# A change to a kernel

A Trainium2 kernel in Tile. Each change is traced through the code before it is run; then its result is given, and at the end why.

## The inputs

From the reference program:

~~~python
D_MODEL = 1024
BATCH = 1
SEQ = 1024
DEPTH = 1
CTX_LEN = 256
GRID_W = 64
CHUNK = 64
EPS = 1e-6
GLA_HEADS = 4
GLA_DK = 64
GLA_DV = 128
GLA_INNER = GLA_HEADS * GLA_DV
GLA_RANK = 16
GLA_GATE_NORM = 16.0
SSD_HEADS = 8
SSD_P = 64
SSD_N = 64
SSD_GROUPS = 2
SSD_INNER = SSD_HEADS * SSD_P
SSD_CONV_DIM = SSD_INNER + 2 * SSD_GROUPS * SSD_N
CONV_K = 3
D_MIX = GLA_INNER + SSD_INNER
D_FF = -(-8 * D_MODEL // (3 * 256)) * 256
PROJ_SIZES = (GLA_HEADS * GLA_DK, GLA_HEADS * GLA_DK, GLA_INNER, GLA_INNER, 2 * GLA_RANK,
              SSD_INNER, SSD_CONV_DIM, 2 * SSD_HEADS)
D_IN_PROJ = sum(PROJ_SIZES)
PROJ_SPLITS = tuple(int(s) for s in np.cumsum(PROJ_SIZES)[:-1])
kernel_name = "hybrid_gla_ssd_prefix_dit_layer"
~~~

The reference program's inputs, by name, type and shape:

~~~text
x: float32 [1, 1024, 1024]
c: float32 [1, 1024]
ctx: float32 [1, 256, 1024]
c_ctx: float32 [1024]
w_mod: float32 [1, 1024, 6144]
b_mod: float32 [1, 6144]
norm_mix_pre: float32 [1, 1024]
norm_mix_post: float32 [1, 1024]
norm_ffn_pre: float32 [1, 1024]
norm_ffn_post: float32 [1, 1024]
w_in: float32 [1, 1024, 2864]
conv_w: float32 [1, 3, 3, 768]
conv_b: float32 [1, 768]
gla_wg_f: float32 [1, 16, 256]
gla_bg_f: float32 [1, 256]
gla_wg_b: float32 [1, 16, 256]
gla_bg_b: float32 [1, 256]
gla_norm: float32 [1, 128]
a_log_f: float32 [1, 8]
a_log_b: float32 [1, 8]
dt_bias_f: float32 [1, 8]
dt_bias_b: float32 [1, 8]
d_skip: float32 [1, 8]
ssd_norm: float32 [1, 512]
w_out: float32 [1, 1024, 1024]
w_gate: float32 [1, 1024, 2816]
w_up: float32 [1, 1024, 2816]
w_down: float32 [1, 2816, 1024]
~~~

## The kernel

This version passes the check below. Parts that the changes do not touch are left out, as marked.

~~~python
from contextlib import ExitStack
import concourse.bass as bass
import concourse.tile as tile
from concourse import mybir
from concourse.masks import make_identity
from concourse._compat import with_exitstack
F16 = mybir.dt.float16
F32 = mybir.dt.float32
I32 = mybir.dt.int32
U8 = mybir.dt.uint8
AF = mybir.ActivationFunctionType
ALU = mybir.AluOpType
MUL, ADD, SUB = ALU.mult, ALU.add, ALU.subtract
P = 128
D = 1024
KT = D // P
T = 1024
# ... lines 18 to 20 left out
NCH = NC_CTX + NL
# ... lines 22 to 44 left out
):
    nc = tc.nc
    V, S, G, PE = nc.vector, nc.scalar, nc.gpsimd, nc.tensor
# ... lines 48 to 56 left out
    ar = ctx.enter_context(tc.tile_pool(name="ar", bufs=1, side="right"))
# ... lines 58 to 64 left out
    def psum(shape=(P, 512), dtype=F32, name="ps"):
        return pp.tile(list(shape), dtype, tag="ps", bufs=6, name=name)
# ... lines 67 to 71 left out
    G.tensor_copy(ident16, ident)
    ones = cons.tile([P, P], F32, name="ones")
    G.memset(ones, 1.0)
    ones16 = cons.tile([P, 1], F16, name="ones16")
    G.tensor_copy(ones16, ones[:, 0:1])
    xi = tmp0.tile([P, 64], I32, name="xi")
    xj = tmp0.tile([P, 64], I32, name="xj")
    G.iota(xi, [[1, 64]], base=0, channel_multiplier=0)
    G.iota(xj, [[0, 64]], base=0, channel_multiplier=1)
# ... lines 81 to 88 left out
    G.iota(xp, [[0, 1]], base=0, channel_multiplier=1)
# ... lines 90 to 115 left out
    def level_masks():
        xi = ssd.tile([P, P], I32, tag="dk", bufs=2, name="xi2")
        xj = ssd.tile([P, P], I32, tag="dk", bufs=2, name="xj2")
        G.iota(xi, [[1, P]], base=0, channel_multiplier=0)
        G.iota(xj, [[0, P]], base=0, channel_multiplier=1)
        V.tensor_tensor(xi, xi, xj, ALU.bitwise_xor)
        for li in range(7):
# ... lines 123 to 126 left out
            for i, (d, x, a) in enumerate(((0, 0, 1), (1, 0, 0), (0, 1, 0), (1, 1, 1))):
                G.tensor_tensor(lvm[:, li, d, x].rearrange("p (n l) -> p n l", l=lv),
# ... lines 129 to 145 left out
    PE.transpose(pt[:, :16], vsc, ident[:16, :16])
    tc.keep_in_program_order(S.activation(sc32[:, :, 0:2].rearrange("p k s -> p s k"),
                                          pt[:, :16].rearrange("p (s k) -> p s k", s=2), AF.Silu))
    V.tensor_copy(sc, sc32[:, :, 0])
    tc.keep_in_program_order(S.preload_act_table_set(LN_EXP))
    def vc(nm, i, n=1):
        return vcol[:, col[nm] + i:col[nm] + i + n]
    def vec_cols():
        pt = psum()
        PE.transpose(pt[:, :nrow], vs1[:nrow, :], ident[:nrow, :nrow])
        V.tensor_copy(vcol, pt[:, :nrow])
        pt = psum()
        PE.transpose(pt[:, :54], vs2, ident[:54, :54])
# ... lines 159 to 166 left out
        S.activation(y, ss, AF.Ln, scale=inv_n, bias=epsc)
        V.tensor_scalar(v, ss, inv_n, EPS, MUL, ADD)
        S.activation(y, y, AF.Exp, scale=-0.5)
# ... lines 170 to 184 left out
    def mm3(ps, lh, ll, rh, rl, start, stop, on=False):
        PE.matmul(ps, lh, rh, start=start, stop=False, skip_group_check=on)
        PE.matmul(ps, lh, rl, start=False, stop=False, skip_group_check=on)
        PE.matmul(ps, ll, rh, start=False, stop=stop, skip_group_check=on)
# ... lines 189 to 210 left out
    class Feeder:
        def __init__(self):
            self.todo, self.ready, self.cur, self.done, self.owed = [], [], None, set(), 0.0
        def add(self, name, load, work):
            self.todo.append((name, load, work))
        def _preload(self):
            if self.todo and not self.ready:
                name, load, work = self.todo.pop(0)
                self.ready.append((name, work(load())))
# ... lines 220 to 275 left out
    def mod_mm(j, piece):
        wm = wms.pop((j, piece))
        ps = psum_f()
        for kk in range(2):
            for q in range(4):
                PE.matmul(ps[32 * q:32 * q + 32, :256], sc32[:, 4 * kk + q, :], wm[:, 4 * kk + q, :],
                          start=(kk == 0), stop=(kk == 1))
        mr = tmp0.tile([P, 256], F32, tag="mr", bufs=2, name="mr")
        tc.keep_in_program_order(S.copy(mr, ps[:, :256]))
        pms[j, piece] = mr
    def mod_fin(j, piece):
        mr = pms.pop((j, piece))
        ps = psum_f()
        for i in range(2):
            PE.matmul(ps[:, 2 * i:2 * i + 2], mr[:, i * P:(i + 1) * P], sel, start=True, stop=True)
# ... lines 291 to 303 left out
    def norm_x(xts, dve=()):
        n = len(xts)
        ss = sm.tile([P, n], F32, tag="ssx", name="ssx")
        for i, xt in enumerate(xts):
# ... lines 308 to 310 left out
            else:
                tc.keep_in_program_order(S.activation(jk, xt, AF.Square, accum_out=ss[:, i:i + 1]))
# ... lines 313 to 323 left out
    for nm, ap, n in (("bm", b_mod[0], 48), ("gp", norm_mix_pre[0], 8),
                      ("gf", norm_ffn_pre[0], 8), ("cb", conv_b[0], 6), ("bgf", gla_bg_f[0], 2),
                      ("bgb", gla_bg_b[0], 2), ("sn", ssd_norm[0], 4), ("gn", gla_norm[0], 1)):
        vq.append(lambda nm=nm, ap=ap, n=n: nc.sync.dma_start(vs1[col[nm]:col[nm] + n, :], rows(ap)))
    vq.append(lambda: nc.sync.dma_start(vs2, conv_w[0].rearrange("a b (m p) -> (a b m) p", p=P)))
# ... lines 329 to 341 left out
    xT = [ar.tile([P, T], F32, tag="oS" if k < 4 else "oG", bufs=4, name=f"xT{k}") for k in range(KT)]
    def x_T(k, g, pool):
        ps = pool()
        for i in range(4):
            t = 2 + 4 * g + i
            PE.transpose(ps[:, i * P:(i + 1) * P], xl[t][:, k * P:(k + 1) * P], ident)
        (V.tensor_copy if k % 2 else S.copy)(xT[k][:, g * 512:g * 512 + 512], ps)
    def norms(ts, dve=()):
        norm_x([xl[t] for t in ts], dve)
    norms((2, 3), (1,))
    norms((4, 5), (1,))
    norms((6, 7), (1,))
    norms((8, 9), (1,))
    for k in range(KT):
        x_T(k, 0, psum)
    x_T(0, 1, psum)
    x_T(1, 1, psum)
    mod_mm(0, 1)
    vec_cols()
    mod_mm(0, 0)
    mod_fin(0, 1)
    mod_fin(0, 0)
    wx = {}
    accs = {(m, i): psum(name=f"cx{m}_{i}") for m in (4, 5, 0) for i in range(2)}
    def proj0(k, ms, halves=(0, 1)):
        for m in ms:
            for i in halves:
                o = slice(i * 512, i * 512 + 512)
                mm3(accs[m, i], wx[m][:, 0, k, :], wx[m][:, 1, k, :], hl[k][:, 0, o], hl[k][:, 1, o],
                    k == 0, k == KT - 1)
    def split_x(k, i, eng):
        o = slice(i * 512, i * 512 + 512)
        mod_split(hl[k][:, :, o], xT[k][:, o], k, 0, 512, eng)
    split_x(0, 0, V)
    wx[4] = split_w(wst[4], KT, P, "x4")
    split_x(0, 1, V)
    wx[5] = split_w(wst[5], KT, P, "x5")
    split_x(1, 0, G)
    wx[0] = split_w(wst[0], KT, P, "x0")
    split_x(1, 1, G)
    proj0(0, (4,))
    for k in range(2, KT):
        x_T(k, 1, psum_f)
    proj0(0, (5, 0))
    for j in range(4):
        if j < 2:
            mod_load(j + 2)
        if j == 2:
            xc_ = [load_x(0), load_x(1)]
            norm_x(xc_)
        for k in (2 * j, 2 * j + 1):
            for i in range(2):
                if j:
                    split_x(k, i, G if k % 2 else V)
        if j:
            proj0(2 * j, (4, 5, 0))
        if j < 3:
            for piece in (1, 0):
                mod_mm(j + 1, piece)
            proj0(2 * j + 1, (4,))
            for piece in (1, 0):
                mod_fin(j + 1, piece)
            proj0(2 * j + 1, (5, 0))
        else:
            proj0(2 * j + 1, (4, 5, 0))
    xin = {}
    for m in (4, 5, 0):
        xin[m] = ar.tile([P, T], F32, tag="oG", bufs=4, name=f"xin{m}")
        for i in range(2):
            tc.keep_in_program_order(S.activation(xin[m][:, i * 512:(i + 1) * 512], accs[m, i], AF.Copy, scale=INV))
    def conv_lat(m, w, i):
        if i == 0:
            xin[m] = ar.tile([P, T], F32, tag="oG", bufs=4, name=f"xin{m}")
        ps = proj_ch(w, *(LAT0, LAT1)[i], psum_f())
        S.activation(xin[m][:, i * 512:(i + 1) * 512], ps, AF.Copy, scale=INV)
    def taps(m, acc=None):
        if acc is None:
            acc = ar.tile([P, T], F32, tag="oS" if m == 4 else "oG", bufs=4, name=f"acc{m}")
        xr = xin[m].rearrange("p (r c) -> p r c", c=GW)
        acr = acc.rearrange("p (r c) -> p r c", c=GW)
        def tap(t9):
            cw = cwcol[:, t9 * 6 + m:t9 * 6 + m + 1]
            if t9 == 4:
                V.tensor_scalar(acc, xin[m], cw, None, MUL)
                return
            dr, dc = t9 // 3 - 1, t9 % 3 - 1
            r0, r1 = max(0, -dr), GR - max(0, dr)
            q0, q1 = max(0, -dc), GW - max(0, dc)
            V.scalar_tensor_tensor(acr[:, r0:r1, q0:q1], xr[:, r0 + dr:r1 + dr, q0 + dc:q1 + dc], cw,
                                   acr[:, r0:r1, q0:q1], MUL, ADD)
        return acc, [lambda t9=t9: tap(t9) for t9 in (4, 0, 1, 2, 3, 5, 6, 7, 8)]
    def conv_pe(m, n, dst):
        dg = dgs[:, n]
        for t9 in range(9):
            S.activation(dg[:, t9], ident, AF.Copy, scale=cwcol[:, t9 * 6 + m:t9 * 6 + m + 1])
        xr = xin[m].rearrange("p (r c) -> p r c", c=GW)
        for i in range(2):
            ps = psum()
            pr_ = ps.rearrange("p (r c) -> p r c", c=GW)
            for t9 in (4, 0, 1, 2, 3, 5, 6, 7, 8):
                dr, dc = t9 // 3 - 1, t9 % 3 - 1
                r0, r1 = max(8 * i, -dr), min(8 * i + 8, GR - max(0, dr))
                q0, q1 = max(0, -dc), GW - max(0, dc)
                PE.matmul(pr_[:, r0 - 8 * i:r1 - 8 * i, q0:q1], dg[:, t9], xr[:, r0 + dr:r1 + dr, q0 + dc:q1 + dc],
                          start=(t9 == 4), stop=(t9 == 8))
            pes.append((m, i, ps, dst))
    pes = []
    def conv_pe_silu(m):
        for m_, i, ps, dst in pes:
            if m_ == m:
                S.activation(dst[:, i * 512:i * 512 + 512], ps, AF.Silu, bias=vc("cb", m))
    xcs = {}
    def conv_ctx(m, w):
        xc = ssd.tile([P, TC], F32, tag="xc", bufs=2, name=f"xc{m}")
        ps = proj_ch(w, *CTX, psum_f())
        S.activation(xc, ps[:, :256], AF.Copy, scale=INV)
        xcs[m] = xc
    def taps_ctx(m):
        xc = xcs[m]
        ac = ssd.tile([P, TC], F32, tag="ac", bufs=2, name=f"ac{m}")
        V.tensor_scalar(ac, xc, cwcol[:, 24 + m:25 + m], None, MUL)
        V.scalar_tensor_tensor(ac[:, 1:], xc[:, :-1], cwcol[:, 18 + m:19 + m], ac[:, 1:], MUL, ADD)
        V.scalar_tensor_tensor(ac[:, :-1], xc[:, 1:], cwcol[:, 30 + m:31 + m], ac[:, :-1], MUL, ADD)
        return ac
    def conv_silu(m, acc, ac):
        dst = bmc if m == 4 else cmc if m == 5 else acc
        S.activation(dst, acc, AF.Silu, bias=vc("cb", m))
        if ac is not None:
            S.activation(ac, ac, AF.Silu, bias=vc("cb", m))
        return dst
    def conv_T(dst, ac, tok):
        for t0, t1 in ((0, 2), (2, 6), (6, 10)):
            ps = psum()
            for t in range(t0, t1):
                src = ac[:, t * P:(t + 1) * P] if t < 2 else dst[:, (t - 2) * P:(t - 1) * P]
                PE.transpose(ps[:, (t - t0) * P:(t - t0 + 1) * P], src, ident)
            S.copy(tok[:, t0:t1, :], ps[:, :(t1 - t0) * P].rearrange("p (t c) -> p t c", c=P))
    def decays():
        for t0, t1 in ((0, 8), (8, 10)):
            ps = psum((P, 1024), F16)
            for t in range(t0, t1):
                PE.transpose(ps[:96, (t - t0) * P:(t - t0 + 1) * P], lrt[:, t, :], ident16)
            S.copy(LRT[:, t0 * P:t1 * P], ps[:96, :(t1 - t0) * P])
        pcs = psum()
        pc = pcs[:, :480].rearrange("p (a d n h) -> p a d n h", a=3, d=2, h=8)
        for d, (i_nm, e_nm) in enumerate((("le", "gt"), ("ge", "lt"))):
            PE.matmul(pcs[:, 80 * d:80 * d + 80], tri[i_nm], av80[:, d], start=True, stop=True)
            PE.matmul(pcs[:, 160 + 80 * d:240 + 80 * d], tri[e_nm], av80[:, d], start=True, stop=True)
            PE.matmul(pcs[:, 320 + 80 * d:400 + 80 * d], ones, av80[:, d], start=True, stop=True)
        S.activation(ecum, pc[:, 0], AF.Exp)
        S.activation(wdec, pc[:, 1], AF.Exp)
        for g in range(2):
            hg = slice(4 * g, 4 * g + 4)
            S.activation(etg[0:64, g], pc[0:64, 2, 0, 0:9, hg], AF.Exp)
            S.activation(etg[64:128, g, 0:2], pc[64:128, 2, 1, 1::-1, hg], AF.Exp)
            S.activation(etg[64:128, g, 2:9], pc[64:128, 2, 1, 9:2:-1, hg], AF.Exp)
        V.tensor_tensor(wdec, wdec, dt, MUL)
    def decay_factors():
        pcc = psum()[:, :128].rearrange("p (d n g h) -> p d n g h", d=2, n=NL, g=2)
        for d in range(2):
            PE.matmul(pcc[:, d], tric[d], e1[:, d, NC_CTX:], start=True, stop=True)
        X = ssd.tile([P, NL, 2, 2, 2, 4], F32, tag="Eh", bufs=2, name="X")
        rX = ssd.tile([P, 64, 4], F32, tag="Eh", bufs=2, name="rX")
        A = ssd.tile([P, 64, 4, 4], F16, tag="ti", bufs=2, name="A")
        for d in range(2):
            V.tensor_copy(X[:, :, :, d, 0], pcc[:, d])
            V.tensor_tensor(X[:, :, :, d, 1], lnd[:, d].rearrange("p n (g h) -> p n g h", g=2), X[:, :, :, d, 0], SUB)
# ... lines 509 to 516 left out
        for n in range(NL):
            PE.transpose(pT[:, n * P:(n + 1) * P], a2[:, n], ident16)
        S.activation(Lw, pT, AF.Identity, scale=isG, bias=cF)
        for h in range(4):
            S.activation(Rr[:, :, h], pT.rearrange("p (n i) -> p n i", i=P), AF.Identity, scale=hF[h], bias=hG[h])
    def skip_factors():
# ... lines 523 to 525 left out
        for n in range(NL):
            PE.matmul(pcb[:, n], pr[:, n * P:(n + 1) * P], gind, start=True, stop=True)
        for g in range(2):
            hg = slice(4 * g, 4 * g + 4)
            V.tensor_tensor(dco[:, :, hg], dt[:, 1, NC_CTX:, hg], pcb[:, :, g:g + 1].to_broadcast((P, NL, 4)), MUL)
        V.tensor_tensor(dco, dco, dskr[:, None, :].to_broadcast((P, NL, 8)), ADD)
# ... lines 532 to 534 left out
    def q4(ap):
        return ap.rearrange("p (h q) -> p h q", q=64)
    def merge_T(kdst, half, src4, nrm):
        ps = psum()
        for i in range(4):
            PE.transpose(ps[:, i * P:(i + 1) * P], src4[i], ident)
# ... lines 541 to 555 left out
    for k2 in range(KT // 2):
        ps = psum_f()
        for kk in range(2):
            for i in range(2):
                PE.transpose(ps[:, kk * 256 + i * P:kk * 256 + i * P + P],
                             xc_[i][:, (2 * k2 + kk) * P:(2 * k2 + kk + 1) * P], ident)
        for kk in range(2):
            k = 2 * k2 + kk
            mod_split(hc[k], ps[:, kk * 256:kk * 256 + 256], k, 1, TC, G if k % 2 else V)
    es_tmp.close()
    feat_es = ExitStack()
    feat = feat_es.enter_context(tc.tile_pool(name="feat", bufs=1))
# ... lines 568 to 570 left out
    ssd = es_ssd.enter_context(tc.tile_pool(name="ssd", bufs=1))
    trs = ssd.tile([P, NCH, 256], F32, tag="xs", bufs=1, name="trs")
    tri = {}
    for i, (nm, op, cm, pat) in enumerate((("le", ALU.is_ge, -1, 1), ("lt", ALU.is_gt, -1, 1),
                                           ("ge", ALU.is_ge, 1, -1), ("gt", ALU.is_gt, 1, -1))):
        tri[nm] = trs[:, i, :P]
        G.affine_select(out=tri[nm], in_=ones, compare_op=op, fill=0.0, base=0,
                        pattern=[[pat, P]], channel_multiplier=cm)
    below = ssd.tile([P, P], U8, name="below")
    G.tensor_copy(below, tri["gt"])
# ... lines 581 to 590 left out
    ecum = feat.tile([P, 2, NCH, 8], F32, name="ecum")
# ... lines 592 to 611 left out
    for d, (bi, al) in enumerate(((dt_bias_f, a_log_f), (dt_bias_b, a_log_b))):
        nc.sync.dma_start(brow[:, d, :], bi.to_broadcast((P, 8)))
        nc.sync.dma_start(arow[:, d, :], al.to_broadcast((P, 8)))
    dskr = cons.tile([P, 8], F32, name="dskr")
    nc.sync.dma_start(dskr, d_skip.to_broadcast((P, 8)))
    e1 = ssd.tile([P, 2, NCH, 8], F32, tag="ti", bufs=2, name="sp1")
    e2 = ssd.tile([P, 2, NCH, 8], F32, tag="ti", bufs=2, name="sp2")
    e3 = ssd.tile([P, 2, NCH, 8], F32, tag="E", bufs=2, name="sp3")
    tc.keep_in_program_order(S.preload_act_table_set(LN_EXP))
    tc.keep_in_program_order(S.activation(arow, arow, AF.Exp))
    for d in range(2):
        V.scalar_tensor_tensor(dt[:, d], p48[:, :, 32 + 8 * d:40 + 8 * d], INV,
                               brow[:, d, None, :].to_broadcast((P, NCH, 8)), MUL, ADD)
    S.activation(e1, dt, AF.Abs)
    S.activation(e1, e1, AF.Exp, scale=-1.0)
# ... lines 627 to 642 left out
    for d in range(2):
        V.scalar_tensor_tensor(av[:, d], dt[:, d], -1.0, arow[:, d, None, :].to_broadcast((P, NCH, 8)), MUL, MUL)
# ... lines 645 to 655 left out
    for i, nm in enumerate(("le", "ge", "gt", "lt")):
        G.tensor_copy(t16[:, i], tri[nm])
# ... lines 658 to 670 left out
    S.activation(ac0, ac0, AF.Silu, bias=vc("cb", 0))
# ... lines 672 to 686 left out
    def xs_part(g, i):
        o = slice(2 * i, 2 * i + 2)
        tc.keep_in_program_order(S.copy(xsl[g][:, 0, o], xs[g][:, 2 + 2 * i:4 + 2 * i]))
        G.tensor_tensor(xsl[g][:, 1, o], xs[g][:, 2 + 2 * i:4 + 2 * i], xsl[g][:, 0, o], SUB)
    def z_unit(g):
        def dst(t):
            i = t - NC_CTX
            if i // 4 == len(zg[g]):
                zg[g].append(ssd.tile([P, 4, 256], F32, tag="zg", bufs=2, name=f"zg{g}"))
            return zg[g][i // 4][:, i % 4, :]
        tok_unit(dst, O_Z + 256 * g, range(2, 10), f"z{g}")
    def z_silu(g):
        for z in zg[g]:
            tc.keep_in_program_order(S.activation(z, z, AF.Silu))
    qT, kT = [None, None], [None, None]
    def qk_units(p):
        def kd():
            if kT[p] is None:
                kT[p] = feat.tile([P, TT], F32, tag="kT", bufs=1, name=f"kT{p}")
            return kT[p]
        def qd():
            if qT[p] is None:
                qT[p] = feat.tile([P, T], F32, tag="qT", bufs=1, name=f"qT{p}")
            return _shift(qT[p])
        ch_unit(kd, O_K + p * P, (LAT0, LAT1, CTX), INV, f"k{p}")
        ch_unit(qd, O_Q + p * P, (LAT0, LAT1), INV * 0.125, f"q{p}")
    class _shift:
        def __init__(self, t):
            self.t = t
        def __getitem__(self, i):
            return self.t[i[0], i[1].start - TC:i[1].stop - TC]
    z_unit(0)
    new_xs(0)
    conv_T(acc0, ac0, xs[0][:, :, 0:P])
    for i in range(2):
        conv_lat(3, wx[3], i)
    conv_ctx(3, wx[3])
    F.fill(FILLS[4])
    conv_T(acc1, ac1, xs[0][:, :, P:256])
    xs_split(0)
    def ssd_states(g, fl):
        hg = slice(4 * g, 4 * g + 4)
        st = ssd.tile([P, 9, 256], F32, tag="st", bufs=1, name=f"st{g}")
        for n in range(9):
            ps = psum()
            for d in range(2):
                t = ORD[d][n]
                xw = ssd.tile([P, 4, 64], F32, tag="xw", bufs=3, name="xw")
                V.tensor_tensor(xw, q4(xs[g][:, t, :]), wdec[:, d, t, hg, None].to_broadcast((P, 4, 64)),
                                              MUL)
                PE.matmul(ps[64 * d:64 * d + 64, :256], bmt[:, t, 64 * g:64 * g + 64], xw, start=True, stop=True)
            if n == 0:
                V.tensor_copy(st[:, 0, :], ps[:, :256])
            else:
                V.tensor_tensor(q4(st[:, n, :]), q4(st[:, n - 1, :]),
                                etg[:, g, n, :, None].to_broadcast((P, 4, 64)), MUL)
                V.tensor_tensor(st[:, n, :], st[:, n, :], ps[:, :256], ADD)
            if 5 <= n < 5 + 4:
                xs_part(g, n - 5)
            F.fill(fl)
        return st
    def ssd_chunks(g, st, fl, side):
        hg = slice(4 * g, 4 * g + 4)
        ssy = sm.tile([P, NL], F32, tag="ssy", name="ssy")
        Et, Gt = {}, {}
        def scores(ci):
            cs = slice(ci * P, (ci + 1) * P)
            pg, pd, pb = psum(), psum(), psum()
            for d, ps in enumerate((pd, pb)):
                o = slice(64 * g + 32 * d, 64 * g + 32 * d + 32)
                PE.matmul(ps, Lw[o, cs], Rr[o, ci].rearrange("r h i -> r (h i)"), start=True, stop=True)
            PE.matmul(pg[:, :P], bmc[64 * g:64 * g + 64, cs], cmc[64 * g:64 * g + 64, cs], start=True, stop=True)
            pd, pb = [ps.rearrange("p (h i) -> p h i", i=P) for ps in (pd, pb)]
            V.copy_predicated(pd, below[:, None, :].to_broadcast((P, 4, P)), pb)
            E = ssd.tile([P, 4, P], F32, tag="E", bufs=2, name="E")
            S.activation(E, pd, AF.Exp)
            Et[ci] = E, pg
        def weights(ci):
            E, pg = Et.pop(ci)
            V.tensor_tensor(E, E, pg[:, None, :P].to_broadcast((P, 4, P)), MUL)
            Eh = ssd.tile([P, 2, 4, P], F16, tag="Eh", bufs=2, name="Eh")
            S.copy(Eh[:, 0], E)
            V.tensor_tensor(Eh[:, 1], E, Eh[:, 0], SUB)
            Gt[ci] = Eh
        def outputs(ci):
            t = ci + NC_CTX
            cs = slice(ci * P, (ci + 1) * P)
            Eh = Gt.pop(ci)
            ti = ssd.tile([P, 2, 256], F32, tag="ti", bufs=2, name="ti")
            pis = []
            for d, cmx in enumerate((cmc, cmd) if g == 0 else (cmd, cmc)):
                pi = psum()
                PE.matmul(pi[:, :256], cmx[64 * d:64 * d + 64, cs],
                          st[64 * d:64 * d + 64, (ci + 1) if d == 0 else (8 - ci), :], start=True, stop=True)
                pis.append(pi)
            py = psum()
            for h in range(4):
                hs = slice(64 * h, 64 * h + 64)
                mm3(py[:, hs], Eh[:, 0, h, :], Eh[:, 1, h, :], xsl[g][:, 0, ci, hs], xsl[g][:, 1, ci, hs], True, True)
            dk = ssd.tile([P, 256], F32, tag="dk", bufs=2, name="dk")
            G.tensor_tensor(q4(dk), q4(xs[g][:, t, :]), dco[:, ci, hg, None].to_broadcast((P, 4, 64)), MUL)
            return ti, pis, py, dk
        def finish(ci, ti, pis, py, dk):
            t = ci + NC_CTX
            for d in range(2):
                V.tensor_tensor(q4(ti[:, d]), q4(pis[d][:, :256]), ecum[:, d, t, hg, None].to_broadcast((P, 4, 64)), MUL)
            G.tensor_tensor(dk, dk, ti[:, 0], ADD)
            V.tensor_tensor(ti[:, 1], ti[:, 1], py[:, :256], ADD)
            V.tensor_tensor(ti[:, 1], ti[:, 1], dk, ADD)
            zz = zg[g][ci // 4][:, ci % 4, :]
            V.tensor_tensor(zz, zz, ti[:, 1], MUL)
            S.activation(dk, zz, AF.Square, accum_out=ssy[:, ci:ci + 1])
        def norm(half):
            rs = rstd_act(ssy[:, 4 * half:4 * half + 4], 4, 1.0 / 256, f"y{half}")
            for i in range(4):
                zz = zg[g][half][:, i, :]
                S.activation(zz, zz, AF.Copy, scale=rs[:, i:i + 1])
        def merge(half):
            for kk in range(2):
                kd = 4 + 2 * g + kk
                if half == 0:
                    oT[kd] = ar.tile([P, 2, T], F16, tag="oS", bufs=4, name=f"oT{kd}")
                merge_T(kd, half, [zg[g][half][:, i, kk * P:(kk + 1) * P] for i in range(4)],
                        ncol[:, 2 * g + kk:2 * g + kk + 1])
        scores(0)
        F.fill(fl)
        weights(0)
        for ci in range(NL):
            if ci + 1 < NL:
                scores(ci + 1)
            F.fill(fl)
            o = outputs(ci)
            if ci + 1 < NL:
                weights(ci + 1)
            finish(ci, *o)
            side(ci)
            if ci == 3:
                norm(0)
            if ci == 5:
                merge(0)
        norm(1)
        return lambda: merge(1)
    qk_units(0)
    z_unit(1)
    st0 = ssd_states(0, FILLS[0])
    F.need("z0")
    z_silu(0)
    acc2, tp2 = taps(2)
    acc3, tp3 = taps(3)
    acs = {}
    sidew = list(tp2) + [lambda: acs.__setitem__(2, taps_ctx(2))] + list(tp3) + [lambda: acs.__setitem__(3, taps_ctx(3))]
    def side0(i):
        for _ in range(3):
            if sidew:
                sidew.pop(0)()
    tc.keep_in_program_order(S.preload_act_table_set(LN_EXP))
    last = ssd_chunks(0, st0, FILLS[2], side0)
    F.fill(FILLS[5])
    last()
    while sidew:
        sidew.pop(0)()
    conv_silu(2, acc2, acs[2])
    conv_silu(3, acc3, acs[3])
    new_xs(1)
    rg = [None, None]
    def r_unit(p):
        def dst(t):
            if rg[p] is None:
                rg[p] = [ar.tile([P, 4, 256], F32, tag="oG", bufs=4, name=f"r0_{i}") for i in range(2)] if p == 0 else \
                    [gla.tile([P, 4, 256], F32, tag="r", bufs=2, name=f"r1_{i}") for i in range(2)]
            return rg[p][(t - NC_CTX) // 4][:, (t - NC_CTX) % 4, :]
        tok_unit(dst, O_R + 256 * p, range(2, 10), f"r{p}")
    def r_silu(p):
        F.need(f"r{p}")
        for t in rg[p]:
            tc.keep_in_program_order(S.activation(t, t, AF.Silu))
        tc.keep_in_program_order(S.preload_act_table_set(LN_EXP))
    def r1_unit():
        def work(w):
            for t in range(2, 10):
                ps = psum_f()
                proj_tok(w, 256, t, ps)
                st = ssd.tile([P, 256], F32, tag="xc", bufs=2, name="r1s")
                S.activation(st, ps[:, :256], AF.Copy, scale=INV)
                nc.sync.dma_start(r1d[(t - 2) * P:(t - 1) * P, :], st)
                yield 2.6
        F.add("r1", lambda: load_tok(O_R + 256, "r1"), work)
    r_unit(0)
    r1_unit()
    F.fill(FILLS[6])
    conv_T(acc2, acs[2], xs[1][:, :, 0:P])
# ... lines 878 to 882 left out
    tc.keep_in_program_order(S.preload_act_table_set(LN_EXP))
# ... lines 884 to 891 left out
    def mod_steps(piece, acc):
        def step(k):
            st = wp.tile([P, D], F32, tag="wst", bufs=nst[0], name="wmst")
            nc.sync.dma_start(st, w_mod[k * P:(k + 1) * P, piece * D:(piece + 1) * D])
            if k == 0:
                acc.append(ar.tile([P, D], F32, tag="hC", bufs=2, name=f"macc{piece}"))
                r = V.tensor_scalar(acc[0], st, sc[:, k:k + 1], None, MUL)
            else:
                r = V.scalar_tensor_tensor(acc[0], st, sc[:, k:k + 1], acc[0], MUL, ADD)
            if piece == 5:
                tc.keep_in_program_order(r)
        return [lambda k=k: step(k) for k in range(KT)]
    def mod_half_steps(piece, acc, tag):
        def step(k):
            st = wp.tile([P, D], F32, tag="wst", bufs=nst[0], name="wmst")
            nc.sync.dma_start(st, w_mod[k * P:(k + 1) * P, piece * D:(piece + 1) * D])
            for i in range(2):
                s = st[:, i * 512:i * 512 + 512]
                if k == 0:
                    acc.append(gla.tile([P, 512], F32, tag=tag, bufs=2, name=f"mh{piece}_{i}"))
                    V.tensor_scalar(acc[i], s, sc[:, k:k + 1], None, MUL)
                else:
                    V.scalar_tensor_tensor(acc[i], s, sc[:, k:k + 1], acc[i], MUL, ADD)
        return [lambda k=k: step(k) for k in range(KT)]
    def mod_row(piece, norm, acc):
        nr = wp.tile([P, D], F32, tag="wst", bufs=nst[0], name="nr")
        br = wp.tile([P, D], F32, tag="wst", bufs=nst[0], name="br")
        nc.sync.dma_start(nr, norm.to_broadcast((P, D)))
        nc.sync.dma_start(br, b_mod[:, piece * D:(piece + 1) * D].to_broadcast((P, D)))
        for hf_ in range(2):
            o = slice(hf_ * 512, hf_ * 512 + 512)
            ps = psum()
            PE.matmul(ps, ones, acc[0][:, o], start=True, stop=True)
            V.tensor_tensor(acc[0][:, o], ps, br[:, o], ADD)
            V.tensor_tensor(acc[0][:, o], acc[0][:, o], nr[:, o], MUL)
    af = cons.tile([P, KT], F32, name="af")
    bf_ = cons.tile([P, KT], F32, name="bf_")
    def mod_col(piece, acc):
        ps = psum()
        for k in range(KT):
            PE.matmul(ps[:, k:k + 1], acc[k // 4][:, (k % 4) * P:(k % 4 + 1) * P], ones[:, 0:1], start=True, stop=True)
# ... lines 933 to 940 left out
    def load_wo(k):
# ... lines 942 to 946 left out
        wo.append(w)
# ... lines 948 to 958 left out
    gla = es_gla.enter_context(tc.tile_pool(name="gla", bufs=1))
# ... lines 960 to 969 left out
    for d, bg in enumerate((gla_bg_f, gla_bg_b)):
        nc.sync.dma_start(bt[:, :, d], bg.to_broadcast((P, 256)).rearrange("p (q c) -> p q c", q=2))
    gs = {}
    def gates(p):
        gh = gs[p] = gla.tile([P, 2, NCH, 2, P], F16, tag="gh", bufs=1, name=f"gh{p}")
        for t0 in (2, 4, 6, 8, 0):
            ps = psum().rearrange("p (t d c) -> p t d c", t=2, d=2)
            for j in range(2):
                PE.matmul(ps[:, j], LRT[:, (t0 + j) * P:(t0 + j + 1) * P], W96[:, :, p * P:(p + 1) * P],
# ... lines 979 to 981 left out
            V.scalar_tensor_tensor(x_.rearrange("p t d c -> p t (d c)"), ps.rearrange("p t d c -> p t (d c)"), INV,
                                   bt[:, p].rearrange("p d c -> p (d c)")[:, None, :].to_broadcast((P, 2, 256)), MUL, ADD)
# ... lines 984 to 992 left out
    def gla_pair(p, after_levels):
# ... lines 994 to 1009 left out
        def decay_of(out_, t, d, mask):
            for s in range(2):
                PE.matmul(out_, gh[:, s, t, d], mask, start=(s == 0), stop=(s == 1))
        def khat(n):
# ... lines 1014 to 1016 left out
            for t in range(t0, t1):
                PE.transpose(pk[:, (t - t0) * P:(t - t0 + 1) * P], kT[p][:, t * P:(t + 1) * P], ident)
            for d in range(2):
                pa = psum()
                for t in range(t0, t1):
                    for s in range(2):
                        PE.matmul(pa[:, (t - t0) * P:(t - t0 + 1) * P], exc[d], gh[:, s, t, d],
# ... lines 1024 to 1033 left out
        def states(d):
# ... lines 1035 to 1040 left out
            for n0 in range(0, 9, 4):
                grp = order[n0:n0 + 4]
                ps = psum()
                for i, t in enumerate(grp):
                    for hh in range(2):
                        PE.matmul(ps[64 * hh:64 * hh + 64, i * P:(i + 1) * P], kht[:, t, 64 * hh:64 * hh + 64],
# ... lines 1047 to 1059 left out
            St.append(st)
# ... lines 1061 to 1102 left out
        def products(li):
            eq, ek = ops.pop(li)
            out_ = [psum().rearrange("p (c i) -> p c i", c=NL) for _ in range(2)]
            for ci in range(NL):
                for hh in range(2):
                    hs = slice(64 * hh, 64 * hh + 64)
                    for b in range(2):
                        j0 = ci * P + 64 * b
                        i0 = ci * P + 64 * (b ^ (LEVELS[li] == 64))
                        PE.matmul(out_[hh][64 * b:64 * b + 64, ci, :], ek[hs, j0:j0 + 64], eq[hs, i0:i0 + 64],
                                  start=True, stop=True)
            return out_
        def place(li, prods):
            lv = LEVELS[li]
            for hh in range(2):
# ... lines 1118 to 1123 left out
                else:
                    V.copy_predicated(Ad[hh], lmask[max(1, 2 * lv)][:, None, :].to_broadcast((P, NL, 64)), prods[hh])
                if lv == 0:
                    for b in range(2):
                        o = slice(64 * b, 64 * b + 64)
                        (S.copy if b else G.tensor_copy)(At[hh][o, :, o], Ad[hh][o])
# ... lines 1130 to 1154 left out
        for d in range(2):
# ... lines 1156 to 1162 left out
            qe.append(e)
# ... lines 1164 to 1170 left out
        def outputs(i):
            p4s = [psum().rearrange("p (c q) -> p c q", c=4) for _ in range(2)]
            for cc in range(4):
                ci = 4 * i + cc
                cs = slice(ci * P, (ci + 1) * P)
                for hh in range(2):
                    PE.matmul(p4s[hh][:, cc, :], At[hh][:, ci, :], v[:, ci + NC_CTX, hh * P:(hh + 1) * P],
                              start=True, stop=False)
                for d in range(2):
                    for hh in range(2):
                        hs = slice(64 * hh, 64 * hh + 64)
                        PE.matmul(p4s[hh][:, cc, :], qe[d][hs, cs], St[d][hs, ci, :], start=False, stop=(d == 1))
            return p4s
        def normed(hh, i, p4):
# ... lines 1185 to 1190 left out
            V.tensor_tensor(rr, rr, rs[:, :, None].to_broadcast((P, 4, P)), MUL)
# ... lines 1192 to 1229 left out
    tc.keep_in_program_order(S.preload_act_table_set(LN_EXP))
# ... lines 1231 to 1247 left out
    def out_tile(t):
# ... lines 1249 to 1253 left out
        for dh in range(2):
# ... lines 1255 to 1259 left out
            pss.append(ps)
# ... lines 1261 to 1270 left out
        S.activation(jk, x2, AF.Square, accum_out=s2)
# ... lines 1272 to 1274 left out
        S.activation(xt, x2, AF.Copy, scale=rs)
        xn[t] = xt
    hf0 = [p_t2.tile([P, 512], F32, name=f"hf0_{k}") for k in range(KT)]
    def h2_T(k, half, hf, act):
        ps = psum()
        for i in range(4):
            PE.transpose(ps[:, i * P:(i + 1) * P], xn[4 * half + i][:, k * P:(k + 1) * P], ident)
# ... lines 1282 to 1325 left out
    def w_stage(key):
        m, f2 = key
        st = []
        for kh in range(2):
# ... lines 1330 to 1332 left out
            st.append(t)
# ... lines 1334 to 1485 left out
    pin = tc.keep_in_program_order
# ... lines 1487 to 1566 left out
    def pass2(s):
# ... lines 1568 to 1571 left out
        G.tensor_tensor(hidf[fb][:, 0], hidf[fb][:, 0], hidf[fa][:, 0], SUB)
# ... lines 1573 to 1590 left out
    X = [psum() for _ in range(4)]
    Y = [psum(), psum(), psum_f(), psum_f()]
# ... lines 1593 to 1595 left out
    for n, (i, s) in enumerate(steps):
# ... lines 1597 to 1599 left out
        for q, (a, w) in enumerate(ops.pop((i, s))):
            acc = (X, Y)[q]
            for t in range(4):
                o = slice(t * P, t * P + P)
                mm3(acc[t], a[:, 0, o], a[:, 1, o], w[:, 0], w[:, 1], s == 0 and (i == 0 or q == 1), s == NS - 1,
                    i > 0 and q == 0)
            if s == NS - 1:
                for t in range(4):
                    if q == 0 and i < 3:
                        S.copy((C11, U2, C22)[i][t], acc[t])
                    if q == 1 and i == 0:
                        V.tensor_tensor(C11[t], C11[t], acc[t], ADD)
                    if i == 2:
                        V.tensor_tensor(C22[t], C22[t], Y[t], ADD)
    tc.keep_in_program_order(S.preload_act_table_set(LN_EXP))
# ... lines 1615 to 1637 left out
    def upper(t):
        x2_load(t)
        last(t, [gain(t, 0, C11[t], G), gain(t, 1, X[t], V)])
    for t in range(4):
# ... lines 1642 to 1649 left out
        o1 = gain(4 + t, 1, C22[t], G)
# ... lines 1651 to 1662 left out
def kernel(**inputs):
# ... lines 1664 to 1670 left out
    for name in _INS:
        a = _np.ascontiguousarray(inputs[name])
        arrays[f"in_{name}_dram"] = a
        args.append(nc.dram_tensor(f"in_{name}_dram", a.shape, _mybir.dt.from_np(a.dtype), kind="ExternalInput").ap())
    for i, (shape, dtype) in enumerate(_OUTS):
        dt = _mybir.dt.from_np(_np.dtype(dtype))
        args.append(nc.dram_tensor(f"out_{i}_dram", shape, dt, kind="ExternalOutput").ap())
# ... lines 1678 to 1682 left out
~~~

## The check

Each version is built for the chip and then run in the instruction-level simulator with its race detector on. The run must end, and the outputs must be finite and agree with the reference within bounds. A version can fail by a data race, a semaphore race, a deadlock, NaN or inf, wrong values, a read of memory that it has not written, or a refusal by the build. The simulator fills memory that was never written with NaN and refuses most reads of bytes that still belong to an earlier tile. Tile gives a tile its slot at its first write; tiles of one tag take their slots in the order in which the code first writes them, while other ready work may be reordered; a deadlock over slots is found when the kernel is built.

## Change 1, to the kernel above

~~~diff
--- before.py
+++ after.py
@@ -773,12 +773,10 @@
             cs = slice(ci * P, (ci + 1) * P)
             Eh = Gt.pop(ci)
             ti = ssd.tile([P, 2, 256], F32, tag="ti", bufs=2, name="ti")
-            pis = []
+            pis = psum()
             for d, cmx in enumerate((cmc, cmd) if g == 0 else (cmd, cmc)):
-                pi = psum()
-                PE.matmul(pi[:, :256], cmx[64 * d:64 * d + 64, cs],
+                PE.matmul(pis[:, 256 * d:256 * d + 256], cmx[64 * d:64 * d + 64, cs],
                           st[64 * d:64 * d + 64, (ci + 1) if d == 0 else (8 - ci), :], start=True, stop=True)
-                pis.append(pi)
             py = psum()
             for h in range(4):
                 hs = slice(64 * h, 64 * h + 64)
@@ -788,10 +786,10 @@
             return ti, pis, py, dk
         def finish(ci, ti, pis, py, dk):
             t = ci + NC_CTX
-            for d in range(2):
-                V.tensor_tensor(q4(ti[:, d]), q4(pis[d][:, :256]), ecum[:, d, t, hg, None].to_broadcast((P, 4, 64)), MUL)
-            G.tensor_tensor(dk, dk, ti[:, 0], ADD)
-            V.tensor_tensor(ti[:, 1], ti[:, 1], py[:, :256], ADD)
+            V.tensor_tensor(ti.rearrange("p d (h q) -> p d h q", q=64), pis.rearrange("p (d h q) -> p d h q", d=2, q=64),
+                            ecum[:, :, t, hg, None].to_broadcast((P, 2, 4, 64)), MUL)
+            V.tensor_tensor(dk, dk, py[:, :256], ADD)
+            V.tensor_tensor(ti[:, 1], ti[:, 1], ti[:, 0], ADD)
             V.tensor_tensor(ti[:, 1], ti[:, 1], dk, ADD)
             zz = zg[g][ci // 4][:, ci % 4, :]
             V.tensor_tensor(zz, zz, ti[:, 1], MUL)
~~~

### Trace

1. The hunks, in order.
 - Hunk 1, `outputs`: `pis = []` and the per-`d` `pi = psum()` become one `pis = psum()`. This is one [128, 512] F32 tile of tag "ps", 2048 bytes per partition, so exactly one PSUM bank. The matmul of `d` now writes columns 256d to 256d+255 of it. The operands `cmx[64 * d:64 * d + 64, cs]` and `st[64 * d:64 * d + 64, ...]` are unchanged.
 - Hunk 2, `finish`, first statement: two Vector multiplies of [P, 4, 64] become one of [P, 2, 4, 64], reading `pis` and `ecum` and writing the whole of `ti`.
 - Hunk 2, `finish`, sums: `G.tensor_tensor(dk, dk, ti[:, 0], ADD)` goes away. `dk` now takes `py` on Vector, and `ti[:, 1]` takes `ti[:, 0]` on Vector.

2. Slots of tag "ps". The old `outputs(ci)` took two tiles for `pis` and one for `py`; the new one takes one and one. `scores(ci + 1)` takes three (`pg, pd, pb`). With bufs=6, the old live set around `weights(ci + 1)` was three of `outputs` plus `pg`, with `pd` and `pb` released after their readers. The new set is one smaller. Does a slot wait become circular? The order of first writes is kept: scores, `pis`, `py`, then `finish` releases both. Demand only falls, and every reader of the old tiles still has a counterpart, so no new cycle arises.

3. Shapes in the combined multiply. `ti` is [P, 2, 256], so `"p d (h q) -> p d h q"` with q=64 gives h=4. `pis` is [P, 512], and d=2, q=64 gives h=4. `ecum` is [P, 2, NCH, 8]; `ecum[:, :, t, hg, None]` is [P, 2, 4, 1], broadcast to (P, 2, 4, 64). For ci=0, t=NC_CTX; conv_T's token ranges (0,2) and (2,10) put that at 2, so ci=7 gives t=9, inside NCH=10. Element (d, h, q) reads `pis` column 256d+64h+q, where matmul `d` put it. The indices agree with the old `ecum[:, d, t, hg, None]`.

4. Legality of that multiply. It has one PSUM input and one SBUF input, with SBUF output in F32. The Trainium skill's PSUM page allows Vector at most one tensor input from PSUM, and only `pis` is one. There are three free dimensions on the broadcast operand. The skill names tensor_tensor's layout as three 3-D patterns, and `V.tensor_tensor(X[:, :, :, d, 1], ...)` already uses free dimensions n, g, h. All operands start at partition 0, so there is no mixed-quadrant input. This closes.

5. The sums. Old: dk+ti0, ti1+py, then their sum. New: dk+py, ti1+ti0, then their sum. The four terms are the same, and F32 rounding differs only in the last bits. `dk` is first written by `G.tensor_tensor(q4(dk), ...)` in `outputs`, then read by Vector in `finish`; this is an ordinary tracked cross-engine dependency. `V.tensor_tensor(dk, dk, py[:, :256], ADD)` has one PSUM input. `ti[:, 0]` and `ti[:, 1]` are both written by the combined multiply before `V.tensor_tensor(ti[:, 1], ti[:, 1], ti[:, 0], ADD)` reads them. In-place writes cover exactly their own inputs. The removed Pool add leaves no reader waiting on it, since `V.tensor_tensor(ti[:, 1], ti[:, 1], dk, ADD)` now reads what Vector's add wrote to `dk`. No value fault here.

6. Accumulation bits in the shared bank. Both matmuls have `start=True, stop=True`. Does the second one's clear of the bank's bits damage the first? It clears bits, not data, over the bank, and the first group has no later matmul to accumulate. Columns 0 to 255 keep their data. No wrong sum arises from the flags.

7. The two matmuls as TensorE sees them. First trip, g=0, ci=0:
 - d=0: stationary `cmc[0:64, 0:128]`, moving `st[0:64, 1, :]`, K=64 on partitions 0 to 63, so the upper row tile. M=128, so the output covers all four quadrants, columns 0 to 255 of the bank.
 - d=1: stationary `cmd[64:128, 0:128]`, moving `st[64:128, 8, :]`, K=64 on partitions 64 to 127, so the lower row tile. The output again covers all four quadrants, columns 256 to 511 of the same bank.
 Middle trip, ci=4: st indices 5 and 4, same placement. Last trip, ci=7: indices 8 and 1, same placement. For g=1 the tuple is `(cmd, cmc)` and the row tiles are the same. So each of the 16 calls has a back-to-back pair from different row tiles into one bank and the same quadrants.

8. Is there anything that keeps that pair apart? In the loop the next TensorE work after d=0 is d=1; no instruction stands between and no wait is printed. The columns are disjoint, so no data dependency links them. Both are on one queue. The Trainium skill's TensorE page says that a LDWEIGHTS with a different row group overlaps an in-flight matmul and that matmuls of different row tiles run concurrently, starting about 4 ns apart; in-order start and end does not separate their streaming. With 256 moving columns each, the writes overlap for almost their whole length.

9. Could concurrent writes at disjoint columns be harmless? The skill's PSUM page says no: two TensorE writes from different row tiles of one tiling mode into one bank × quadrant raise the collision error at 4 or more fp32 columns per matmul, and software must synchronise them. Here there are 256 columns. Tile gives two TensorE instructions queue order only, which does not cover row tiles of one tiling mode; giving each row tile its own PSUM tile does. The removed `pi = psum()` per `d` supplied that.

10. Test of the suspicion against the neighbours. Might the pair be safe because the kernel shares banks this way elsewhere? `scores` gives `pd` and `pb` their own banks for row tiles 64g and 64g+32. `products` uses `out_[hh]` per row half, with b selecting only output partitions. The GLA `outputs` uses `p4s[hh]` per row half. In `ssd_states` the two matmuls share `ps`, but both contract over all 128 tokens and land in `ps[64 * d:64 * d + 64, ...]`, which are column tiles. None of these closes the suspicion; the changed pair is a different case.

11. Weighing. Slots, shapes, sums and flags close. The remaining fault is the pair of half-array matmuls into one bank with nothing ordering them, met at the first `outputs(0)` of the first `ssd_chunks` and repeated in every trip. Values might come out right in a simulator that computes each matmul atomically, but the race detector is on and the bank conflict does not depend on the schedule, since nothing orders the two. The forecast is a failure by PSUM bank conflict between the d=0 and d=1 matmuls; what could avert it is only a detector that does not model row tiles.

Verdict before the run: it fails with a data race (chance of passing: 12 in 100).

### Result

The version failed with a data race.

~~~text
PsumBankConflict: PSUM bank conflict (core 0): PE WRITE(ps_2095) and the earlier PE WRITE(ps_2095) both use PSUM bank 3, partitions 0-31, and nothing orders them: the earlier instruction is PE instruction #2068 and engine PE is only synchronized with PE instructions through #2013. PSUM collision: two Tensor Engine matmuls from different row tiles (stationary operands at SBUF partitions 0 and 64, tiling mode 64x128) write the same PSUM bank quadrant (partitions 0-127 and 0-127) without ordering. The PE array runs different row tiles of one tiling mode concurrently; on trn2 this is NRT error 1004 (PSUM_COLLISION) at 4 or more fp32 columns per matmul and silently wrong sums at 1-2 columns.
Prior Instruction I-2096 :  PE Matmult wait:S[DVE_49]>=303 out=[dt.float32@ps_2095_set:[[512, 128], [1, 256]]] in=[dt.float32@st0_1757_set+256:[[2304, 64], [1, 256]], dt.float32@cmc_941_set:[[1024, 64], [1, 128]]] start_tensor_calc=True stop_tensor_calc=True tile_size=(64, 128) tile_position=(0, 0)  update:S[PE_49]++1
Current Instruction I-2097 :  PE Matmult wait:S[DMAHW4_49]>=96 out=[dt.float32@ps_2095_set+256:[[512, 128], [1, 256]]] in=[dt.float32@st0_1757_set+149504:[[2304, 64], [1, 256]], dt.float32@cmd_942_set+65536:[[1024, 64], [1, 128]]] start_tensor_calc=True stop_tensor_calc=True tile_size=(64, 128) tile_position=(64, 0)  update:S[PE_49]++1
~~~

## Trying a fix

Steps 7 to 9 found this fault. I-2096 and I-2097 are the d=0 and d=1 matmuls of `outputs`, at row positions 0 and 64, both writing `ps_2095`, bank 3. A Vector read of `pis` between them supplies the missing wait and keeps one bank and one multiply.

~~~diff
--- before.py
+++ after.py
@@ -778,4 +778,6 @@
                 PE.matmul(pis[:, 256 * d:256 * d + 256], cmx[64 * d:64 * d + 64, cs],
                           st[64 * d:64 * d + 64, (ci + 1) if d == 0 else (8 - ci), :], start=True, stop=True)
+                if d == 0:
+                    V.tensor_copy(ti[:, 0, 0:1], pis[:, 0:1])
             py = psum()
             for h in range(4):
~~~

The copy waits for the d=0 matmul, and Tile's bank-level tracking makes the d=1 matmul wait for the copy even though their columns differ. The combined multiply later overwrites the copied column, so values stay. `ti` is now first written in `outputs`, after `finish(ci - 1)` in program order, and two slots suffice. The main risk is that tracking by columns alone would leave the pair unordered. Chance of passing: 86 in 100.

The patched version passed the check.

The pass confirms that the d=1 matmul is now ordered after the d=0 one, with one bank, the combined multiply and the new sums kept; the patched version was not run on a chip. The copy is a real wait, so the patch cures the fault. It gives up any overlap of the two matmuls and adds a Vector instruction, for which TensorE has to wait. The printed neighbours need no such mend.

## Why change 1 failed

The deciding rule is in the Trainium skill's PSUM page: different row tiles of one tiling mode may not write one bank and quadrant at once, and queue order does not separate them. Before the change, `pi = psum()` per `d` gave each row tile its own bank. The fault is also one that a chip would meet: the page reports error 1004 for such writes at 4 or more fp32 columns, and these have 256. This kernel on a chip: not run.

The trace in hindsight. The forecast was right, by the real cause. Steps 7 to 9 decided it.

Step 10 is false where it says `products` "uses `out_[hh]` per row half, with b selecting only output partitions". `b` also enters `j0 = ci * P + 64 * b` and `i0`, so it selects operand columns as well. The same step leaves out that the GLA `outputs` first writes `p4s[hh]` from `At[hh][:, ci, :]`, which contracts over all 128 partitions; only its `qe` matmuls are per row half. The conclusion stands, since no bank there takes matmuls of one tiling mode from different row tiles. Step 3 misquotes `conv_T`, whose ranges are (0, 2), (2, 6) and (6, 10); the latent tokens still start at 2, and the index check holds.

Step 4's combined `tensor_tensor`, with three free dimensions, leans on the similar `V.tensor_tensor(X[:, :, :, d, 1], ...)`. The patched version keeps that multiply and the new sums and passes, so the build accepts the form and the values hold within the bounds. Step 2's slot count rests partly on left-out pool lines, but the patched version, which still takes one tile for `pis`, built without a deadlock. The failing run settles the closing doubt: the detector models row tiles.

To carry over. When matmul outputs are merged into one PSUM bank, compare the start partitions of their stationary operands: different row tiles of one tiling mode writing the same bank and quadrants need separate banks, or a real wait or an explicit drain, even at disjoint columns.
